# A change to a kernel

A Trainium2 kernel in raw Bass. Each change is traced through the code before it is run; then its result is given, and at the end why.

## The inputs

From the reference program:

~~~python
D_MODEL = 1024
BATCH = 1
SEQ = 1024
DEPTH = 2
N_MIXERS = 2
EPS = 1e-6
A_HEADS = 8
A_HEAD_DIM = D_MODEL // A_HEADS
A_KEY_DIM = A_HEADS * A_HEAD_DIM
A_VAL_DIM = A_HEADS * A_HEAD_DIM
A_QKV_DIM = 2 * A_KEY_DIM + A_VAL_DIM
A_IN_DIM = A_QKV_DIM + A_VAL_DIM + 2 * A_HEADS
CONV_WIDTH = 4
CHUNK = 64
B_HEADS = 8
B_HEAD_DIM = D_MODEL // B_HEADS
B_WIDTH = B_HEADS * B_HEAD_DIM
B_IN_DIM = 4 * B_WIDTH
Q_BLOCK = 128
N_A_LAYERS = (DEPTH + 1) // 2
N_B_LAYERS = DEPTH // 2
kernel_name = 'hybrid_gated_deltanet_stick_breaking'
_drawn_inputs = setup_inputs
def setup_inputs(seed: int = 0) -> dict:
    key = jax.random.key(seed)
    ks = jax.random.split(key, 14)
    f32 = jnp.float32
    x = jax.random.normal(ks[0], (BATCH, SEQ, D_MODEL), f32)
    norm_w = 1.0 + 0.02 * jax.random.normal(ks[1], (DEPTH, D_MODEL), f32)
    a_w_in = jax.random.normal(ks[2], (N_A_LAYERS, D_MODEL, A_IN_DIM), f32) * D_MODEL ** -0.5
    a_conv_w = jax.random.normal(ks[3], (N_A_LAYERS, CONV_WIDTH, A_QKV_DIM), f32) * CONV_WIDTH ** -0.5
    a_a_log = jnp.log(jax.random.uniform(ks[4], (N_A_LAYERS, A_HEADS), f32, 1.0, 16.0))
    dt = jnp.exp(jax.random.uniform(ks[5], (N_A_LAYERS, A_HEADS), f32, np.log(1e-3), np.log(1e-1)))
    a_dt_bias = dt + jnp.log(-jnp.expm1(-dt))
    a_o_norm = 1.0 + 0.02 * jax.random.normal(ks[6], (N_A_LAYERS, A_HEAD_DIM), f32)
    a_w_out = jax.random.normal(ks[7], (N_A_LAYERS, A_VAL_DIM, D_MODEL), f32) * A_VAL_DIM ** -0.5
    b_w_in = jax.random.normal(ks[8], (N_B_LAYERS, D_MODEL, B_IN_DIM), f32) * D_MODEL ** -0.5
    b_w_out = jax.random.normal(ks[9], (N_B_LAYERS, B_WIDTH, D_MODEL), f32) * B_WIDTH ** -0.5
    final_norm_w = 1.0 + 0.02 * jax.random.normal(ks[10], (D_MODEL,), f32)
    return {'x': x, 'norm_w': norm_w, 'a_w_in': a_w_in, 'a_conv_w': a_conv_w, 'a_a_log': a_a_log,
            'a_dt_bias': a_dt_bias, 'a_o_norm': a_o_norm, 'a_w_out': a_w_out,
            'b_w_in': b_w_in, 'b_w_out': b_w_out, 'final_norm_w': final_norm_w}
def setup_inputs(seed=0):
    import zlib
    import numpy as np
    out = dict(_drawn_inputs(seed))
    spreads = {}
    factors = {}
    for name, (base, spread) in spreads.items():
        noise = np.random.default_rng([zlib.crc32(name.encode()), seed]).standard_normal(out[name].shape)
        drawn = base * np.exp(spread * noise) if base else spread * noise
        out[name] = __import__('jax').numpy.asarray(drawn.astype(out[name].dtype))
    for name, factor in factors.items():
        out[name] = (out[name] * factor).astype(out[name].dtype)
    return out
~~~

## The kernel

This version passes the check below. Parts that the changes do not touch are left out, as marked.

~~~python
from contextlib import ExitStack
from math import log
import concourse.bass as bass
from concourse import mybir
ALU = mybir.AluOpType
ACT = mybir.ActivationFunctionType
F32 = mybir.dt.float32
F32R = mybir.dt.float32r
P = 128
D = 1024
T = 1024
KB = D // P
NC = T // P
# ... lines 14 to 47 left out
def build(nc, x, norm_w, a_w_in, a_conv_w, a_a_log, a_dt_bias, a_o_norm, a_w_out,
          b_w_in, b_w_out, final_norm_w, out):
    V, A, G, PE = nc.vector, nc.scalar, nc.gpsimd, nc.tensor
# ... lines 51 to 59 left out
    with ExitStack() as ctx:
# ... lines 61 to 64 left out
        psum = ctx.enter_context(nc.psum_tensor("psum", [P, 8, HALF], F32))
        u_hi = sb("u_hi", [P, KB, T], F32R)
# ... lines 67 to 69 left out
        u_lo = sb("u_lo", [P, KB, T], F32R)
# ... lines 71 to 78 left out
        w_hi = sb("w_hi", [P, 2, KB, P], F32R)
        w_lo = sb("w_lo", [P, 2, KB, P], F32R)
# ... lines 81 to 90 left out
        def xT(cb):
            return home[:, cb, :] if cb < HOME else late[:, cb - HOME, :]
# ... lines 93 to 135 left out
        after = sb("after", [P, P], F32R, delta_mem)
# ... lines 137 to 182 left out
        hi_done, lo_done = sem("hi_done"), sem("lo_done")
        proj_ready, proj_taken = sem("proj_ready"), sem("proj_taken")
# ... lines 185 to 232 left out
        inv_up = [sig(f"inv_up{g}", LEVELS - 1) for g in range(2)]
        small_const = sem("small_const")
        ks_ready = sig("ks_ready", NC - 1)
        rhs_done = sig("rhs_done", NC - 1)
        vn_ready = sig("vn_ready", NC)
        vn_done = sig("vn_done", NC)
        su_ready = sig("su_ready", NC - 1)
        state_done = sig("state_done", NC - 1)
        o_ready = sig("o_ready", 2)
        osq_done = sig("osq_done", 2)
        o_copied = sig("o_copied", 2)
        osum_ready = sig("osum_ready", 2)
        oln_done = sig("oln_done", 2)
        ors_ready = sig("ors_ready", 2)
        on_done = sig("on_done", 2)
        og_done = sig("og_done", 2)
        bqk_done = sig("bqk_done", 4)
        gn_done = sig("gn_done", 1)
        bg_done = sig("bg_done", 1)
        vt_ready = sig("vt_ready", 2)
        vt_done = sig("vt_done", 2)
        sc_ready = sig("sc_ready", NC)
        mask_done = sig("mask_done", NC)
        soft_a = sig("soft_a", NC)
        soft_b = sig("soft_b", NC)
        soft_c = sig("soft_c", NC)
        sp_done = sig("sp_done", NC)
        scan_done = sig("scan_done", NC)
        arg_done = sig("arg_done", NC)
        a_done = sig("a_done", NC)
        at_ready = sig("at_ready", 12)
        at_done = sig("at_done", 12)
        av_ready = sig("av_ready", NC)
        bo_done = sig("bo_done", 2, 1)
        block = ctx.enter_context(nc.Block())
        engines = 5
        def arrive(eng):
            eng.drain().then_inc(phase, 1)
        def all_arrived(eng, n):
            eng.wait_ge(phase, engines * n)
        B_COLS = (0, D, 3 * D, 2 * D)
        SEQ = ["gate"] + [(part, h) for h in range(2) for part in "qkv"]
# ... lines 275 to 288 stand in the diff
        def heads_of(key):
            return EARLY if key[0] == "early" else 2 if key[0] == "last" else KB
        def tiles(t, key):
            slot = NUMBER[key] % 2
            if key[0] == "last":
                return t[:, slot].rearrange("p (k c) m -> p k (c m)", k=2)
            return t[:, slot, 0:heads_of(key)]
        def load_w(eng, key, src):
            n = NUMBER[key]
            if n >= 2:
                eng.wait_ge(lo_done, n - 1)
            eng.dma_start(tiles(w_raw, key), src).then_inc(w_in[n % 2], 16)
        def split_hi(key):
            n = NUMBER[key]
            A.wait_ge(w_in[n % 2], (n // 2 + 1) * 16)
            if key in (("out", 0), ("out", 1)):
                A.wait_ge(pair_ready, FACTORS)
            elif n >= 2:
                A.wait_ge(proj_ready, FREED[SEQ[n - 2]])
            A.activation(tiles(w_hi, key), tiles(w_raw, key), ACT.Copy).then_inc(hi_done, 1)
        def split_lo(key):
            G.wait_ge(hi_done, NUMBER[key] + 1)
            G.tensor_tensor(tiles(w_lo, key), tiles(w_raw, key), tiles(w_hi, key).bitcast(F32),
                            ALU.subtract).then_inc(lo_done, 1)
        def after_next(key):
            return SEQ[NUMBER[key] + 2]
        U_ROUND = {"gate": 0, ("out", 0): 1}
        BY_K = ("gate", ("z", H - 1), ("early", 0), ("out", 0))
        def products(key, first, last):
            n, by_k, ks = NUMBER[key], key in BY_K, heads_of(key)
            for m in range(first, last):
                if by_k:
                    k, half, part = m // 6, m % 6 // 3, m % 3
                else:
                    half, k, part = m // (3 * ks), m % (3 * ks) // 3, m % 3
                if m == 0:
                    PE.wait_ge(lo_done, n + 1)
                if k == 0 and part == 0 and n > 0:
                    PE.wait_ge(proj_taken, FIRST[key] + half - 1)
                if key == ("out", 0) and k == 0 and part == 0:
                    PE.wait_ge(pair_dve, 5 * (PAIRS - 1) - half)
                if key in U_ROUND and half == 0 and part == 0:
# ... lines 331 to 333 left out
                mm = PE.matmul(psum[:, half], (w_hi, w_hi, w_lo)[part][:, n % 2, k],
                               (u_hi, u_lo, u_hi)[part][:, k, half * HALF:(half + 1) * HALF],
                               start=k == 0 and part == 0, stop=k == ks - 1 and part == 2)
                if k == ks - 1 and part == 2:
                    mm.then_inc(proj_ready, 1)
                elif key == ("z", H - 1) and half == 1 and part == 2:
                    mm.then_inc(u_free, 1)
        def last_group(i):
            half, cb, key = i // KB, i % KB, ("last", i % KB // 4)
            PE.wait_ge(lo_done, NUMBER[key] + 1)
            PE.wait_ge(proj_taken, LAST_GROUP + i - 1)
            PE.wait_ge(ol_lo, 3 + half)
            c = slice(cb % 4 * P, (cb % 4 + 1) * P)
            for k in range(2):
                for part in range(3):
                    mm = PE.matmul(psum[:, i % 2], tiles((w_hi, w_hi, w_lo)[part], key)[:, k, c],
                                   (u_hi, u_lo, u_hi)[part][:, EARLY + k, half * HALF:(half + 1) * HALF],
                                   start=k == 0 and part == 0, stop=k == 1 and part == 2)
            mm.then_inc(proj_ready, 1)
# ... lines 353 to 361 left out
        def ring(t, f):
            slot = (f // 2 + NUMBER["last", 0]) % 2
# ... lines 364 to 367 left out
        def late_square(cb):
            return sq[:, cb % 2, half_range(cb // 2 % 2)]
# ... lines 370 to 381 left out
        def factor_hi(f):
            if f < 4:
                A.wait_ge(pair_in[0], 32)
                A.wait_ge(proj_ready, LAST_GROUP + KB + (f // 2 + 1) * KB // 2)
# ... lines 386 to 391 left out
            A.activation(ring(w_hi, f), left(f), ACT.Copy).then_inc(s_hi, 1)
# ... lines 393 to 401 left out
        def factor_lo(f):
            G.wait_ge(s_hi, f + 1)
            G.tensor_tensor(ring(w_lo, f), left(f), ring(w_hi, f).bitcast(F32), ALU.subtract).then_inc(s_lo, 1)
# ... lines 405 to 415 left out
        def plain_products(first, last):
            for m in range(first, last):
                g, k, part = m // MMS, m % MMS // 3, m % 3
                name = (("p1", "p2"), ("b12", "p3"))[g // 2][k // HALF_KB]
                if k == 0 and part == 0:
                    PE.wait_ge(s_lo, 2 * (g % 2) + 2)
                    if g < 2:
                        PE.wait_ge(proj_taken, LAST_GROUP + 2 * KB - 1 + g)
                    else:
                        PE.wait_ge(pair_act, g - 1)
                if part == 0:
                    PE.wait_ge(ub_lo_dve, LO_DVE.index((name, k % HALF_KB)) + 1)
                mm = PE.matmul(psum[:, g % 2], ring((w_hi, w_hi, w_lo)[part], 2 * (g % 2) + k // HALF_KB)[:, k % HALF_KB],
                               right(*((u_hi, t_hi), (u_lo, t_lo), (u_hi, t_hi))[part], name, k % HALF_KB),
                               start=k == 0 and part == 0, stop=k == KB - 1 and part == 2)
                if k == KB - 1 and part == 2:
                    mm.then_inc(pair_ready, 1)
        def pair_products(p, first, last):
            for m in range(first, last):
                g, j, part = m // GROUP, m % GROUP // 3, m % 3
                name, f = ORDER[g], first_of(p) + g
                if j == 0 and part == 0:
                    PE.wait_ge(s_lo, f + 1)
                    if name in ("p2", "p5"):
                        PE.wait_ge(pair_act, 2 * p + (3 if name == "p2" else 4))
                    elif name in ("p7", "p4", "p3"):
                        PE.wait_ge(pair_dve, 5 * p - 5 + {"p7": 1, "p4": 2, "p3": 3}[name])
                    elif p > 1:
                        PE.wait_ge(pair_dve, 5 * p - 5 - (1 if name == "p1" else 0))
                    else:
                        PE.wait_ge(pair_act, 3 if name == "p1" else 4)
                if p == 1 and part == 0:
                    if (name, j) in LO_DVE:
                        PE.wait_ge(ub_lo_dve, LO_DVE.index((name, j)) + 1)
                    else:
                        PE.wait_ge(ub_lo_pool, LO_POOL.index((name, j)) + 1)
                mm = PE.matmul(pair_bank(p, name), ring((w_hi, w_hi, w_lo)[part], f)[:, j],
                               right(*((u_hi, t_hi), (u_lo, t_lo), (u_hi, t_hi))[part], name, j),
                               start=name in STARTS and j == 0 and part == 0, stop=j == KB // 2 - 1 and part == 2,
                               skip_group_check=name not in STARTS)
                if j == KB // 2 - 1 and part == 2:
                    mm.then_inc(pair_ready, 1)
        def tail_products(key, g, cols, ks):
            n = NUMBER[key]
            for k in ks:
                for part in range(3):
                    mm = PE.matmul(psum[:, (g - FIRST["out", 0]) % 2, 0:cols.stop - cols.start],
                                   (w_hi, w_hi, w_lo)[part][:, n % 2, k], (u_hi, u_lo, u_hi)[part][:, k, cols],
                                   start=k == 0 and part == 0, stop=k == KB - 1 and part == 2)
# ... lines 465 to 472 stand in the diff
            return [sum(fill[:s + 1]) for s in range(len(fill))]
        FILLS = {-1: ([(part, 1) for part in "qkv"], 0, [n * 3 // 4 for n in in_all(SLOT_FILL)])}
        for t in range(H - 2):
            FILLS[t] = ([("z", t)] + [(part, t + 2) for part in "qkv"], 0, in_all(SLOT_FILL))
        ENDING = [("z", H - 2), ("z", H - 1)] + [("early", cb) for cb in range(KB)]
        FILLS[H - 2] = (ENDING, 0, in_all(FILL_6))
        FILLS[H - 1] = (ENDING, sum(FILL_6), [sum(FILL_6) + n for n in in_all(FILL_7)])
        assert FILLS[H - 1][2][-1] == sum(6 * heads_of(key) for key in ENDING)
        def fill_range(t, s):
            blocks, begin, ends = FILLS[t]
            return blocks, ends[s - 1] if s else begin, ends[s]
        def fill(t, s):
            blocks, first, last = fill_range(t, s)
            for key in blocks:
                size = 6 * heads_of(key)
                lo, hi = max(first, 0), min(last, size)
                if lo < hi:
                    products(key, lo, hi)
                first, last = first - size, last - size
        def ended(t, s):
            blocks, first, last = fill_range(t, s)
            ends = []
            for key in blocks:
                size = 6 * heads_of(key)
                for half, end in enumerate((size - 3 if key in BY_K else size // 2, size)):
                    if first < end <= last:
                        ends.append((key, half))
                first, last = first - size, last - size
            return ends
        def blocks_ended(t, s):
            return [key for key, half in ended(t, s) if half == 1]
        def corners(n):
            return psum[0:SIDE, n, 0:4 * SIDE].rearrange("p (i c) -> p i c", i=4)
        def half_range(half):
            return slice(half * HALF, (half + 1) * HALF)
        STEP_AT = [sum(sum(STEP_FILL, ())[:n]) for n in range(2 * NC + 1)]
        class Fill:
            def __init__(self, run, unit):
                self.run, self.unit, self.done = run, unit, 0
            def to(self, products_before):
                while self.run is not None and self.done + self.unit <= products_before:
                    self.run(self.done // self.unit)
                    self.done += self.unit
        Q_BLOCKS = list(range(NC - 1, -1, -1))
# ... lines 517 to 530 left out
        def _(sp):
# ... lines 532 to 548 left out
            for k in range(HOME, KB):
                sp.dma_start(resid[0, k], xT(k)).then_inc(res_out, 16)
# ... lines 551 to 558 left out
            def store_o(t, half):
                og_done.wait(sp, t, half + 1)
                sp.dma_start(o_rows[t, :, half_range(half)], o_nrm[:, :]).then_inc(o_out[half], 16)
            def load_next(key):
                load_w(sp, key, wao_v[:, 0:EARLY, key[1] * P:(key[1] + 1) * P] if key[0] == "early" else of_a(key))
            for t in range(-1, H - 2):
                n = NUMBER["v", t + 2]
# ... lines 566 to 585 left out
            for k in range(HOME, KB):
                sp.dma_start(xT(k), resid[0, k]).then_inc(late_in, 16)
            for cb in range(HOME + 1, KB):
                load_next(("early", cb))
            for i in range(2):
                load_w(sp, ("last", i), wao_v[:, EARLY:H, i * HALF:(i + 1) * HALF])
            def load_pair(p):
                if p == 0:
                    sp.wait_ge(lo_done, NUMBER["last", 1] + 1)
# ... lines 595 to 601 left out
            def store_b(h, part_no):
                half = 1 - part_no
                bo_done.wait(sp, h, part_no + 1)
                sp.dma_start(b_rows[h][:, half_range(half)], o_row[:, h % 2, half_range(half)]).then_inc(o_out[h % 2], 16)
            load_pair(0)
            load_pair(1)
            for k in range(KB):
                sp.wait_ge(proj_taken, LAST_GROUP + KB + k + 1)
                sp.dma_start(resid[1, k], xT(k)).then_inc(res_out, 16)
# ... lines 611 to 624 left out
            for key in TAIL[2:4]:
# ... lines 626 to 628 left out
            for k in (0, 1):
                sp.dma_start(xT(k), resid[1, k]).then_inc(x_in[k], 16)
            all_arrived(sp, 2)
            for k in range(2, KB):
                sp.dma_start(xT(k), resid[1, k]).then_inc(x_in[k], 16)
            for key in TAIL[4:]:
                load_w(sp, key, wbo_v[:, :, key[1] * P:(key[1] + 1) * P])
                if key == TAIL[5]:
# ... lines 637 to 644 left out
        def _(pool):
# ... lines 646 to 669 left out
            def levels(first, last, n):
                for l in range(first, last):
# ... lines 672 to 717 left out
            def early_lo(k):
                pool.wait_ge(oe_hi, k + 1)
                G.tensor_tensor(u_lo[:, k, :], o_raw[:, k, :], u_hi[:, k, :].bitcast(F32),
# ... lines 721 to 750 left out
            def add_b_squares():
                for cb in range(1, KB):
# ... lines 753 to 755 left out
                    r = half_range(0)
                    G.tensor_tensor(acc[:, r], acc[:, r], sq[:, cb % 2, r], ALU.add).then_inc(b_acc, 1)
            def input_lo(name, first=0, last=HALF_KB):
                for j in range(first, last):
                    pool.wait_ge(ub_hi, HI_ORDER.index((name, j)) + 1)
                    src = b12[:, j] if name == "p4" else right(o_raw, t_raw, name, j)
                    G.tensor_tensor(right(u_lo, t_lo, name, j), src, right(u_hi, t_hi, name, j).bitcast(F32),
# ... lines 763 to 800 left out
            for key in TAIL[2:]:
                split_lo(key)
        @block.scalar
        def _(act):
            def square(rnd, cb):
                if cb >= 3:
                    acc_done.wait(act, rnd, cb - 2)
                A.activation(acc[:, :] if cb == 0 else sq[:, cb % 2], xT(cb), ACT.Square
                             ).then_inc(sq_done.handle, 1)
            def input_hi(name, j):
                dst, src, scale = right(u_hi, t_hi, name, j), right(o_raw, t_raw, name, j), 1.0
                if name in ("p1", "p2", "p3"):
                    cb = j if name == "p1" else HALF_KB + j
                    if cb >= EARLY:
                        act.wait_ge(proj_ready, LAST_GROUP + KB * (1 if name == "p2" else 2))
                    src = xT(cb)[:, half_range(1 if name == "p3" else 0)]
# ... lines 817 to 826 left out
            def scaled_b12(j):
                A.activation(b12[:, j], xT(j)[:, half_range(1)], ACT.Copy,
                             scale=cols[:, NORM_COL + KB + j:NORM_COL + KB + j + 1]).then_inc(b12_done, 1)
            def b_square(cb):
                r = half_range(0)
                if cb >= 3:
                    act.wait_ge(b_acc, cb - 2)
                A.activation(acc[:, r] if cb == 0 else sq[:, cb % 2, r], xT(cb)[:, r], ACT.Square).then_inc(b_sq, 1)
            def b_square_late(cb):
# ... lines 836 to 839 left out
                A.activation(late_square(cb), xT(cb)[:, half_range(1)], ACT.Square).then_inc(b_sq, 1)
            def u_upper(rnd, cb):
                col = NORM_COL + KB * rnd + cb
                A.activation(u_hi[:, cb, :], xT(cb), ACT.Copy, scale=cols[:, col:col + 1]
# ... lines 844 to 849 left out
            def output_upper(k):
                if k < H - 1:
                    act.wait_ge(o_back[k], 32 if k < EARLY else 16)
                A.activation(u_hi[:, k, :], o_raw[:, k, :], ACT.Copy).then_inc(u_hi_done, 1)
            def take(key, half, dst):
                act.wait_ge(proj_ready, FIRST[key] + half + 1)
                A.activation(dst, psum[:, half], ACT.Copy).then_inc(proj_taken, 1)
            A.preload_act_table_set(LN_EXP)
            def transposed(cb):
                if cb % 2 == 0:
                    for half in range(2):
                        act.wait_ge(xt_ready, 2 * cb + half + 1)
                        A.activation(xT(cb)[:, half_range(half)], psum[:, (2 * cb + half) % 6 + 2],
# ... lines 863 to 877 left out
            for half in range(2):
                take("gate", half, gate_T[:, half_range(half)])
# ... lines 880 to 916 left out
            def silu_vz(t):
# ... lines 918 to 920 left out
                if t >= 0:
                    act.wait_ge(proj_taken, FIRST["z", t] + 2)
# ... lines 923 to 939 left out
            def late_hi(t, half):
                og_done.wait(act, t, half + 1)
                A.activation(u_hi[:, t, half_range(half)], o_raw[:, t, half_range(half)], ACT.Copy
                             ).then_inc(ol_hi, 1)
            def early_hi(k):
                act.wait_ge(o_back[k], 16)
                A.activation(u_hi[:, k, :], o_raw[:, k, :], ACT.Copy).then_inc(oe_hi, 1)
# ... lines 947 to 957 left out
            def prepare(h, s):
# ... lines 959 to 969 left out
                if s == 2:
                    for n, (dst, bk) in enumerate(((flat(decT[:, c]), 6), (eg, 4))):
                        args_ready.wait(act, h, n + 1)
                        A.activation(dst, banks(bk), ACT.Exp).then_inc(dec_ready.handle, 1)
# ... lines 974 to 1021 left out
            for i in range(2 * KB):
# ... lines 1023 to 1026 left out
                act.wait_ge(proj_taken, LAST_GROUP + i + 1)
# ... lines 1028 to 1042 left out
            def take_plain(g):
                act.wait_ge(pair_ready, g + 1)
                A.activation(b_raw[:, g % 2, half_range(g // 2)], psum[:, g % 2], ACT.Copy).then_inc(pair_act, 1)
            def take_pair(p, name):
                first = 0 if p % 2 == 0 else 2
                n, dst = (1, b_raw[:, first + 1]) if name == "p1" else (2, b_raw[:, first])
# ... lines 1049 to 1056 left out
                A.activation(dst[:, half_range(0)], pair_bank(p, name), ACT.Copy).then_inc(pair_act, 1)
# ... lines 1058 to 1091 left out
            def softplus(h, s, last_weights=False):
                w, slot, bk = (Q_BLOCKS[s] + 1) * P, s % 2, 2 + 2 * (s % 2)
                mask_done.wait(act, h, s + 1)
                A.activation(soft[:, slot, 0:w], banks(bk)[:, 0:w], ACT.Abs).then_inc(soft_a.handle, 1)
# ... lines 1096 to 1107 left out
                        ended_pair(14 * h + 10)
                    fill.to(STEP_AT[2 * s])
                    if not follow and s == 0:
                        split_hi(("out", 0))
                    if s + 2 < NC:
                        softplus(h, s + 2)
                    elif follow:
                        softplus(h + 1, s + 2 - NC, s == NC - 2)
                    if not follow and s == 0:
                        split_hi(("out", 1))
                    fill.to(STEP_AT[2 * s + 1])
                    if s == 1:
                        gn_done.wait(act, h, 1)
                        bo_done.wait(act, h - 1, 2)
                        A.activation(b_g[:, :], b_raw[:, 2], ACT.Silu).then_inc(bg_done.handle, 1)
                        A.preload_act_table_set(LN_EXP)
                    if not follow and s < H - 1:
                        output_upper(s)
                fill.to(2 * PAIR - GROUP)
            softplus(0, 0)
            for f in range(6, 10):
                ended_pair(f)
            softplus(0, 1)
            for h in range(H - 1):
                attend(h, True)
            attend(H - 1, False)
            arrive(act)
            all_arrived(act, 2)
            output_upper(H - 1)
            def inverse_rms_of_tokens(n):
                act.wait_ge(fin_ready, n + 1)
                if n > 0:
                    act.wait_ge(fin_sum, n)
                A.activation(sq[:, 0], banks(FIN_BANKS[n]), ACT.Square,
                             accum_out=fin_s[:, n, 0:1]).then_inc(fin_sum, 1)
                act.wait_ge(fin_sum, n + 1)
                A.activation(fin_s[:, n, 1:2], fin_s[:, n, 0:1], ACT.Ln, bias=eps_d[:, 0:1], scale=1.0 / D
                             ).then_inc(fin_ln, 1)
                act.wait_ge(fin_ln, n + 1)
                A.activation(fin_s[:, n, 1:2], fin_s[:, n, 1:2], ACT.Exp, scale=-0.5).then_inc(fin_rs, 1)
            for j in range(2, len(TAIL)):
# ... lines 1149 to 1155 stand in the diff
            def u_lower(rnd, cb):
                col = NORM_COL + KB * rnd + cb
                dve.wait_ge(u_hi_done, KB * rnd + cb + 1)
                V.scalar_tensor_tensor(out=u_lo[:, cb, :], in0=xT(cb), scalar=cols[:, col:col + 1],
                                       in1=u_hi[:, cb, :].bitcast(F32), op0=ALU.mult, op1=ALU.subtract
                                       ).then_inc(u_lo_done, 1)
            def input_lo(name, j):
                dst, hi = right(u_lo, t_lo, name, j), right(u_hi, t_hi, name, j).bitcast(F32)
                dve.wait_ge(ub_hi, HI_ORDER.index((name, j)) + 1)
                if name in ("p6", "b12"):
                    V.tensor_tensor(dst, b12[:, j] if name == "b12" else right(o_raw, t_raw, name, j), hi, ALU.subtract).then_inc(ub_lo_dve, 1)
                else:
                    cb = j if name == "p1" else HALF_KB + j
                    col = NORM_COL + KB + cb
                    V.scalar_tensor_tensor(out=dst, in0=xT(cb)[:, half_range(1 if name == "p3" else 0)],
                                           scalar=cols[:, col:col + 1], in1=hi, op0=ALU.mult, op1=ALU.subtract
                                           ).then_inc(ub_lo_dve, 1)
            def difference_t1(j):
                dve.wait_ge(b12_done, j + 1)
                dve.wait_ge(col_done, 1)
                V.scalar_tensor_tensor(out=right(o_raw, t_raw, "p5", j), in0=xT(j)[:, half_range(0)],
                                       scalar=minus_col[:, j:j + 1], in1=b12[:, j], op0=ALU.mult, op1=ALU.add
                                       ).then_inc(t_made, 1)
            def sums_t(j):
                low_col, high_col = NORM_COL + KB + j, NORM_COL + KB + HALF_KB + j
                t3, t2, t4 = right(o_raw, t_raw, "p7", j), right(o_raw, t_raw, "p6", j), b12[:, j]
                n = HALF_KB + 3 * j
                dve.wait_ge(b12_done, j + 1)
                dve.wait_ge(proj_taken, LAST_GROUP + KB + HALF_KB + j + 1)
                V.scalar_tensor_tensor(out=t3, in0=xT(HALF_KB + j)[:, half_range(1)],
                                       scalar=cols[:, high_col:high_col + 1], in1=b12[:, j],
                                       op0=ALU.mult, op1=ALU.subtract).then_inc(t_made, 1)
                dve.wait_ge(t_made, n + 1)
                V.scalar_tensor_tensor(out=t2, in0=xT(j)[:, half_range(0)], scalar=cols[:, low_col:low_col + 1],
                                       in1=t3, op0=ALU.mult, op1=ALU.add).then_inc(t_made, 1)
                dve.wait_ge(t_made, n + 2)
                V.scalar_tensor_tensor(out=t4, in0=xT(HALF_KB + j)[:, half_range(0)],
                                       scalar=cols[:, high_col:high_col + 1], in1=t2,
                                       op0=ALU.mult, op1=ALU.subtract).then_inc(t_made, 1)
            def take_pair(p, name):
                first = 0 if p % 2 == 0 else 2
                one, two = b_raw[:, first], b_raw[:, first + 1]
                before, after_half = half_range(0), half_range(1)
# ... lines 1199 to 1216 left out
            def output_lower(k):
                dve.wait_ge(u_hi_done, KB + k + 1)
                V.tensor_tensor(u_lo[:, k, :], o_raw[:, k, :], u_hi[:, k, :].bitcast(F32),
# ... lines 1220 to 1229 left out
            def transposed(cb):
                if cb % 2 == 1:
                    for half in range(2):
                        dve.wait_ge(xt_ready, 2 * cb + half + 1)
                        V.tensor_copy(xT(cb)[:, half_range(half)],
# ... lines 1235 to 1276 left out
            def conv_tap(h, tap_no):
# ... lines 1278 to 1280 left out
                if w == 0:
# ... lines 1282 to 1287 left out
                    dve.wait_ge(proj_taken, FIRST["qkv"[s], h] + 2)
# ... lines 1289 to 1293 left out
            def take_a(key, half):
# ... lines 1295 to 1309 left out
                dve.wait_ge(proj_ready, FIRST[key] + half + 1)
                V.tensor_tensor(raw[:, slot, 3 + half * HALF:3 + (half + 1) * HALF], psum[:, half],
                                rsb[:, half_range(half)], ALU.mult).then_inc(proj_taken, 1)
            def add_output(cb, group, first_late):
                half = (group - FIRST["early", 0]) % 2 if group < LAST_GROUP else (group - LAST_GROUP) // KB
                if cb >= HOME:
                    dve.wait_ge(late_in, first_late)
                dve.wait_ge(proj_ready, group + 1)
                V.tensor_tensor(xT(cb)[:, half_range(half)], psum[:, group % 2], xT(cb)[:, half_range(half)], ALU.add
                                ).then_inc(proj_taken, 1)
            def take(key, half):
                if key[0] == "early":
                    add_output(key[1], FIRST[key] + half, 16 * (KB - HOME))
                else:
                    take_a(key, half)
            def late_lo(t, half, n):
                dve.wait_ge(ol_hi, n)
                V.tensor_tensor(u_lo[:, t, half_range(half)], o_raw[:, t, half_range(half)],
                                u_hi[:, t, half_range(half)].bitcast(F32), ALU.subtract
# ... lines 1329 to 1337 left out
            def norm_o(t, half):
# ... lines 1339 to 1344 left out
                if t >= EARLY:
                    dve.wait_ge(proj_ready, FIRST["z", H - 1] + 2)
                    dst = o_raw[:, t, half_range(half)]
                V.tensor_tensor(dst, o_nrm[:, :], z_s[:, half_range(half)], ALU.mult).then_inc(og_done.handle, 1)
# ... lines 1349 to 1524 left out
            def softplus_sum(h, s):
                w, slot, bk = (Q_BLOCKS[s] + 1) * P, s % 2, 2 + 2 * (s % 2)
                soft_c.wait(dve, h, s + 1)
                V.scalar_tensor_tensor(out=soft[:, slot, 0:w], in0=banks(bk)[:, 0:w], scalar=0.0,
# ... lines 1529 to 1536 left out
            def exponent(h, s):
                w, slot, bk = (Q_BLOCKS[s] + 1) * P, s % 2, 2 + 2 * (s % 2)
                scan_done.wait(dve, h, s + 1)
                V.tensor_tensor(stick[:, slot, 0:w], banks(bk)[:, 0:w], stick[:, slot, 0:w],
# ... lines 1541 to 1586 left out
                        mask(h, s + 2)
                        if s == 5:
                            scale_qk(h + 1, slice(0, P))
                    else:
                        mask(h + 1, s + 2 - NC)
                    if s == NC - 1:
                        fill.to(STEP_AT[2 * s + 1] - GROUP)
                        copy_aT(h, s, 0)
                    scan(*ahead)
                    if s == 0:
                        scale_v(h, 0)
                    if s < NC - 1:
                        copy_aT(h, s, 0)
                    exponent(*ahead)
                    fill.to(STEP_AT[2 * s + 1])
                    copy_aT(h, s, 1)
                    if s == 0:
                        scale_v(h, 1)
                    if s == 4:
                        gate_out(h, 0)
                gate_out(h, 1)
                fill.to(2 * PAIR - GROUP)
            dve.sem_inc(bo_done.handle, 2)
            dve.wait_ge(res_out, 16 * (KB - HOME + KB))
            dve.wait_ge(nrs_done, 2)
            for part in (slice(0, 2 * P), slice(2 * P, T)):
                scale_qk(0, part)
            ended_pair(5)
            dve.wait_ge(consts, CONSTS_A + 2)
            mask(0, 0)
            ended_pair(7)
            rms_by_tokens(1)
            softplus_sum(0, 0)
            ended_pair(8)
            scan(0, 0)
            ended_pair(9)
            exponent(0, 0)
            mask(0, 1)
            dve.wait_ge(rst_done, 2)
            for h in range(H - 1):
                attend(h, True)
            attend(H - 1, False)
# ... lines 1629 to 1639 stand in the diff
                    dve.wait_ge(fin_in, 16)
                dve.wait_ge(fin_rs, n + 1)
                if n >= 4:
                    dve.wait_ge(out_done[n % 4], 16 * (n // 4))
# ... lines 1644 to 1652 stand in the diff
            for i in range(2):
                g = FIRST[TAIL[-1]] + i
# ... lines 1655 to 1660 stand in the diff
        def _(pe):
            def block_sum(rnd):
                acc_done.wait(pe, rnd, KB - 1)
                pe.wait_ge(consts_d, 2)
                for half in range(2):
                    mm = PE.matmul(psum[:, 2 + half], ones[:, :], acc[:, half * HALF:(half + 1) * HALF],
                                   start=True, stop=True)
                mm.then_inc(nsum_ready, 1)
            def rms_to_tokens(rnd):
                pe.wait_ge(nrs_done, rnd + 1)
                for n in range(NC):
                    mm = PE.matmul(psum[:, 5, n:n + 1], rsb[:, n * P:(n + 1) * P], ident[:, 0:1],
                                   start=True, stop=True)
                mm.then_inc(rst_ready, 1)
            pe.wait_ge(consts, 2)
            pe.wait_ge(par_in, 48)
            PE.transpose(psum[:, 0, 0:P], rows[:, :], ident[:, :]).then_inc(cols_ready, 1)
            pe.wait_ge(cols_done, 1)
            for cb in range(KB):
                pe.wait_ge(x_in[cb], 16)
                for half in range(2):
                    n = 2 * cb + half
                    if n >= 6:
                        m = n - 6
                        pe.wait_ge((xt_act, xt_dve)[m // 2 % 2], 2 * (m // 4) + m % 2 + 1)
                    for i in range(4):
                        mm = PE.transpose(psum[:, n % 6 + 2, i * P:(i + 1) * P],
                                          x_stage[:, 4 * half + i, cb * P:(cb + 1) * P], ident[:, :])
                    mm.then_inc(xt_ready, 1)
                if cb >= 3:
                    products("gate", 6 * (cb - 3), 6 * (cb - 2))
            products("gate", 6 * (KB - 3), 6 * KB)
            pe.wait_ge(xt_act, KB)
            pe.wait_ge(xt_dve, KB)
            block_sum(0)
            arrive(pe)
            products(("q", 0), 0, MMS)
            rms_to_tokens(0)
            pe.wait_ge(proj_taken, 2)
            for n in range(NC):
                mm = PE.transpose(gate_bank[:, n, :], gate_T[:, n * P:(n + 1) * P], ident[:, :])
            mm.then_inc(gate_pe, 1)
# ... lines 1703 to 1757 left out
            def prepare(h, s):
                c = h % 2
                if s == 0:
# ... lines 1761 to 1764 left out
                    for n in range(2):
                        sq_ready.wait(pe, h, n + 1)
                        for half in range(2):
                            mm = PE.matmul(psum[:, 4 + 2 * n + half], ones[:, :], sq_kq[n][:, half_range(half)],
                                           start=True, stop=True)
                        mm.then_inc(sums_ready.handle, 1)
                if s == 2:
                    sum_in.wait(pe, h, 2)
                    ln_done.wait(pe, h, 2)
                    for mask, bk in ((after[:, :], 6), (ones_r[:, :], 4)):
                        for half in range(2):
                            for i in range(2):
                                mm = PE.matmul(bank(bk + half), mask, half_of(sumT[:, i], half),
# ... lines 1778 to 1784 left out
                if s == 4:
                    norm_done.wait(pe, h, 2)
                    for half in range(2):
                        if half == 1:
                            dec_ready.wait(pe, h, 3)
                        for src, bk in ((kT, (6, 4)[half]), (qT, (7, 5)[half])):
                            for i in range(4):
                                n = 4 * half + i
                                mm = PE.matmul(psum[:, bk, i * P:(i + 1) * P], kT[:, c, n, :], src[:, c, n, :],
# ... lines 1794 to 1859 left out
            def late_squares(first, last):
                for cb in range(first, last):
                    pe.wait_ge(b_sq, KB + cb + 1)
                    PE.matmul(psum[:, 3], ones[:, :], late_square(cb), start=cb == 0, stop=cb == KB - 1).then_inc(b_sum, 1)
                if last == KB:
                    PE.matmul(psum[:, 2], ones[:, :], acc[:, half_range(0)], start=True, stop=True).then_inc(nsum_ready, 1)
# ... lines 1866 to 1871 left out
            def project(h, first, last):
                for p in range(2):
                    lo, hi = max(first - PAIR * p, 0), min(last - PAIR * p, PAIR)
                    if lo < hi:
                        pair_products(2 * h + p, lo, hi)
            def scores(h, s):
                w, bk, qb = (Q_BLOCKS[s] + 1) * P, 2 + 2 * (s % 2), Q_BLOCKS[s]
                for c in range(0, w, HALF):
                    n = min(HALF, w - c)
                    mm = PE.matmul(psum[:, bk + c // HALF, 0:n], b_q[:, qb * P:(qb + 1) * P],
# ... lines 1882 to 1895 left out
            def weigh(h, s):
                qb = Q_BLOCKS[s]
                t = slice(qb % 4 * P, (qb % 4 + 1) * P)
                at_done.wait(pe, h, sum(gs <= s for gs, _ in GROUPS))
                if s == 0:
                    vt_done.wait(pe, h, 2)
                elif s == 4:
                    bo_done.wait(pe, h, 1)
                for blk in range(qb + 1):
                    mm = PE.matmul(psum[:, 7, t], b_v[:, blk, :], aT[:, s % 2, blk],
                                   start=blk == 0, stop=blk == qb)
                mm.then_inc(av_ready.handle, 1)
            def transpose_v(h, half):
                if half == 0:
                    pe.wait_ge(pair_act, 4 * h + 5)
                    pe.wait_ge(pair_dve, 10 * h + 4)
                    bo_done.wait(pe, h - 1, 2)
                else:
                    vt_done.wait(pe, h, 1)
                for i in range(4):
                    n = 4 * half + i
                    mm = PE.transpose(psum[:, 7, i * P:(i + 1) * P],
                                      b_raw[:, 3, n * P:(n + 1) * P], ident[:, :])
                mm.then_inc(vt_ready.handle, 1)
            def attend(h, follow):
                fill = Fill(None if not follow else lambda m: project(h + 1, m, m + 1), 1)
                for s in range(NC):
                    middle, step_end = STEP_AT[2 * s + 1:2 * s + 3]
                    if s + 2 < NC:
                        arg_done.wait(pe, h, s + 1)
                        scores(h, s + 2)
                    elif follow:
                        if s + 2 == NC:
                            bqk_done.wait(pe, h + 1, 4)
                        arg_done.wait(pe, h, s + 1)
                        scores(h + 1, s + 2 - NC)
                    if s == 0:
                        fill.to(FIRST_FILL)
                        transpose_v(h, 0)
                    transpose_a(h, s, 0)
                    if s >= 1:
# ... lines 1937 to 1942 stand in the diff
                    transpose_a(h, s, 1)
                    if s == NC - 1:
                        weigh(h, s)
                    fill.to(step_end)
            bqk_done.wait(pe, 0, 4)
            scores(0, 0)
            pair_products(1, 2 * GROUP, 4 * GROUP)
            rms_to_tokens(1)
            pair_products(1, 4 * GROUP, 6 * GROUP)
            pe.wait_ge(rst_done, 2)
            scores(0, 1)
            pair_products(1, 6 * GROUP, PAIR)
# ... lines 1955 to 1966 stand in the diff
                    pe.wait_ge(fin_done, {3: 1, 4: 2, 5: 3, 7: 4}[n])
                for cb in range(KB):
                    mm = PE.transpose(psum[:, FIN_BANKS[n] + cb // 4, cb % 4 * P:(cb % 4 + 1) * P],
# ... lines 1970 to 1976 stand in the diff
            key, g = TAIL[-1], FIRST[TAIL[-1]]
            pe.wait_ge(lo_done, NUMBER[key] + 1)
            pe.wait_ge(proj_taken, g - 1)
            tail_products(key, g, QUARTERS[0], range(KB)).then_inc(proj_ready, 1)
            pe.wait_ge(proj_taken, g)
            tail_products(key, g + 1, QUARTERS[1], range(KB // 2))
            transpose_tokens(4)
            tail_products(key, g + 1, QUARTERS[1], range(KB // 2, KB)).then_inc(proj_ready, 1)
            for n in range(5, NC):
                transpose_tokens(n)
_INS = ["x", "norm_w", "a_w_in", "a_conv_w", "a_a_log", "a_dt_bias", "a_o_norm", "a_w_out",
        "b_w_in", "b_w_out", "final_norm_w"]
def kernel(**inputs):
    import numpy as np
    import concourse.bacc as bacc
    from concourse.bass_utils import run_bass_kernel_spmd
    nc = bacc.Bacc("TRN2", target_bir_lowering=False, num_devices=1, dynamic_dma_scratch_size=1024)
    arrays, args = {}, []
    for name in _INS:
        a = np.ascontiguousarray(inputs[name])
        arrays[f"in_{name}"] = a
        args.append(nc.dram_tensor(f"in_{name}", a.shape, mybir.dt.from_np(a.dtype), kind="ExternalInput").ap())
    out = nc.dram_tensor("out", inputs["x"].shape, F32, kind="ExternalOutput").ap()
    build(nc, *args, out)
    r = run_bass_kernel_spmd(nc, [arrays], core_ids=[0])
    return r.results[0]["out"]
~~~

## The check

Each version is built for the chip and then run in the instruction-level simulator with its race detector on. The run must end, and the outputs must be finite and agree with the reference within bounds. A version can fail by a data race, a semaphore race, a deadlock, NaN or inf, wrong values, a read of memory that it has not written, or a refusal by the build. The simulator fills memory that was never written with NaN and refuses most reads of bytes that still belong to an earlier tile.

## Change 1, to the kernel above

~~~diff
--- before.py
+++ after.py
@@ -275,14 +275,14 @@
         for t in range(H):
             SEQ += [("z", t)] + ([(part, t + 2) for part in "qkv"] if t + 2 < H else [])
         SEQ += [("early", cb) for cb in range(KB)] + [("last", i) for i in range(2)]
-        TAIL = [("out", cb) for cb in range(KB)] + [("again", cb) for cb in range(1, KB)]
+        TAIL = [("out", cb) for cb in range(KB)] + [("again", cb) for cb in range(2, KB)]
         SEQ += TAIL
         NUMBER = {key: n for n, key in enumerate(SEQ)}
         FIRST, FREED = {}, {}
         n_groups = 0
         for key in SEQ:
             FIRST[key] = n_groups
-            n_groups += 8 if key[0] == "last" else 1 if key in TAIL[1:-1] else 2
+            n_groups += 8 if key[0] == "last" else 1 if key in TAIL[2:-1] else 2
             FREED[key] = n_groups
         FREED["last", 0] -= 4
         LAST_GROUP = FIRST["last", 0]
@@ -465,8 +465,20 @@
             return mm
         def tail_group(key):
             PE.wait_ge(lo_done, NUMBER[key] + 1)
-            PE.wait_ge(proj_taken, FIRST[key] - 1)
+            PE.wait_ge(proj_taken, FIRST["out", 0] + key[1] - 1 if key in TAIL[2:4] else FIRST[key] - 1)
             tail_products(key, FIRST[key], half_range(int(key[0] == "again")), range(KB)).then_inc(proj_ready, 1)
+        SECOND_BANKS = (3, 5)
+        SECOND_AT = ((0, 2), (2, 4), (4, 5), (5, 6), (6, 7))
+        def second_block(half, first, last):
+            if first == 0:
+                PE.wait_ge(lo_done, NUMBER["out", 1] + 1)
+            for k in range(first, last):
+                for part in range(3):
+                    mm = PE.matmul(psum[:, SECOND_BANKS[half]], (w_hi, w_hi, w_lo)[part][:, NUMBER["out", 1] % 2, k],
+                                   (u_hi, u_lo, u_hi)[part][:, k, half_range(half)],
+                                   start=k == 0 and part == 0, stop=k == KB - 1 and part == 2)
+            if last == KB:
+                mm.then_inc(proj_ready, 1)
         QUARTERS = [slice(HALF + i * 2 * P, HALF + (i + 1) * 2 * P) for i in range(2)]
         FIN_BEHIND = {TAIL[9 + n]: n for n in range(4)}
         def in_all(fill):
@@ -1149,7 +1161,7 @@
                 split_hi(TAIL[j])
                 if TAIL[j - 2] in FIN_BEHIND:
                     inverse_rms_of_tokens(FIN_BEHIND[TAIL[j - 2]])
-            for n in range(4, NC):
+            for n in range(3, NC):
                 inverse_rms_of_tokens(n)
         @block.vector
         def _(dve):
@@ -1629,11 +1641,12 @@
             arrive(dve)
             all_arrived(dve, 2)
             def add_block(key, half):
-                cb, g = key[1], FIRST[key] + (half if key == ("out", 0) else 0)
+                cb, g = key[1], FIRST[key] + (half if key in TAIL[:2] else 0)
                 if half == 0:
                     dve.wait_ge(x_in[cb], 32)
                 dve.wait_ge(proj_ready, g + 1)
-                V.tensor_tensor(xT(cb)[:, half_range(half)], psum[:, (g - FIRST["out", 0]) % 2],
+                bk = SECOND_BANKS[half] if key == TAIL[1] else (g - FIRST["out", 0]) % 2
+                V.tensor_tensor(xT(cb)[:, half_range(half)], psum[:, bk],
                                 xT(cb)[:, half_range(half)], ALU.add).then_inc(proj_taken, 1)
             def normalise(n):
                 if n == 0:
@@ -1644,9 +1657,10 @@
                 V.scalar_tensor_tensor(out=fin_o[:, n % 4], in0=banks(FIN_BANKS[n]), scalar=fin_s[:, n, 1:2],
                                        in1=fin_w[:, :], op0=ALU.mult, op1=ALU.mult).then_inc(fin_done, 1)
             output_lower(H - 1)
-            for half in range(2):
-                add_block(("out", 0), half)
-            for j in range(1, len(TAIL) - 1):
+            for key in TAIL[:2]:
+                for half in range(2):
+                    add_block(key, half)
+            for j in range(2, len(TAIL) - 1):
                 add_block(TAIL[j], int(TAIL[j][0] == "again"))
                 if TAIL[j - 1] in FIN_BEHIND:
                     normalise(FIN_BEHIND[TAIL[j - 1]])
@@ -1655,6 +1669,8 @@
                 dve.wait_ge(proj_ready, g + 1)
                 V.tensor_tensor(xT(KB - 1)[:, QUARTERS[i]], psum[:, (g - FIRST["out", 0]) % 2, 0:2 * P],
                                 xT(KB - 1)[:, QUARTERS[i]], ALU.add).then_inc(proj_taken, 1)
+                if i == 0:
+                    normalise(3)
             for n in range(4, NC):
                 normalise(n)
         @block.tensor
@@ -1937,6 +1953,8 @@
                         weigh(h, s - 1)
                     if not follow and s >= 1:
                         products(("out", 0), 6 * s - 6, 6 * s)
+                        if s >= 3:
+                            second_block(0, *SECOND_AT[s - 3])
                     fill.to(middle)
                     if s == 0:
                         transpose_v(h, 1)
@@ -1955,12 +1973,15 @@
             for h in range(H - 1):
                 attend(h, True)
             attend(H - 1, False)
+            second_block(1, 0, KB - 1)
             bo_done.wait(pe, H - 1, 2)
             arrive(pe)
             products(("out", 0), 6 * KB - 6, 6 * KB)
+            for half in range(2):
+                second_block(half, KB - 1, KB)
             def transpose_tokens(n):
                 if n == 0:
-                    pe.wait_ge(proj_taken, FIRST["again", 1])
+                    pe.wait_ge(proj_taken, FIRST["again", 2])
                 elif n in (4, 6):
                     pe.wait_ge(proj_taken, n_groups - (n == 4))
                 if n in (3, 4, 5, 7):
@@ -1970,7 +1991,7 @@
                                       xT(cb)[:, n * P:(n + 1) * P], ident[:, :])
                 mm.then_inc(fin_ready, 1)
             all_arrived(pe, 2)
-            for key in TAIL[1:-1]:
+            for key in TAIL[2:-1]:
                 tail_group(key)
                 if key in FIN_BEHIND:
                     transpose_tokens(FIN_BEHIND[key])
~~~

### Trace

1. The hunks in order, with D=T=1024, KB=8, HALF=512:
- `TAIL` loses `("again", 1)` and has 14 keys. `("out", 1)` now owns two groups.
- `tail_group` gets another `proj_taken` threshold for `TAIL[2:4]`. The new `second_block` writes PSUM banks 3 and 5.
- ACT: the closing `inverse_rms_of_tokens` loop starts at 3.
- DVE `add_block`: both halves for `TAIL[:2]`, reading banks 3/5 for out1.
- DVE loop: the four early adds, then j from 2. `normalise(3)` moves between the two quarter adds.
- PE `attend`: `second_block(0, ...)` at s>=3. After the last attend comes `second_block(1, 0, 7)`, then k=7 of both halves after `arrive`.
- `transpose_tokens(0)` waits on `FIRST["again", 2]`, and the tail loop is `TAIL[2:-1]`.

2. Numbering. Let F = `FIRST["out", 0]`. out0 has F, F+1; out1 F+2, F+3; out2 F+4; out3 F+5; out7 F+9; again2 F+10; again6 F+14; again7 F+15 and F+16. `n_groups` = F+17, the same as before (2+13+2). PE signals in this order: out0's two groups end in `products(("out", 0), 42, 48)`, giving F+1 and F+2. Then `second_block(0, 7, 8)` gives F+3 and `second_block(1, 7, 8)` gives F+4. DVE waits `g + 1` with g = F+2, F+3 for out1. The counts agree.

3. Does every k get multiplied once? For half 0, `SECOND_AT[s - 3]` at s=3..7 gives (0,2),(2,4),(4,5),(5,6),(6,7), then (7,8): k=0..7. Half 1 gets 0..6, then 7. `start` falls at k=0 part 0 and `stop` at k=7 part 2, once per bank. The Trainium skill's PSUM page says a first matmul clears bits over the written bank's quadrants only. The groups open in banks 0, 1, 3 and 5 therefore leave one another alone.

4. Are `u_hi`/`u_lo` ready when read? `products(("out", 0), 6*s-6, 6*s)` covers k=s-1 just before. At s=3, k=0,1 are read with 0..2 already consumed by out0; at s=5, k=4 with s-1=4; at s=7, k=6 with s-1=6. The wait itself is inside the omitted lines of the `key in U_ROUND and half == 0 and part == 0` branch, once per k, and out0 reads both halves of that k behind it. PE issues these later reads after it, so they inherit it. k=7 of out1 follows out0's k=7.

5. Weights of out1. `second_block` waits `lo_done >= NUMBER["out", 1] + 1` when `first == 0`, for both halves. ACT issues `split_hi(("out", 1))` at s==0 of the last attend, behind `pair_ready >= FACTORS`, so the ring factors in that slot have been consumed. Could Pool's `split_lo` of out1 stand after Pool's second barrier, leaving PE stuck before `arrive(pe)`? The Pool lines are omitted. The printed tail starts at `TAIL[2:]`, so out1 comes earlier, but its position against the barrier is not visible. No printed line shows a cycle.

6. When is the out1 slot overwritten? `split_hi(out3)` waits `FREED[out1]` = F+4, signalled by the last matmul of `second_block(1, 7, 8)`. `split_hi(out2)` waits `FREED[out0]` = F+2 and writes out0's slot. Raw buffer: `load_w(out3)` waits `lo_done >= NUMBER[out1] + 1`. Matmuls complete in program order by the skill's TensorE page, so F+4 also covers half 0.

7. Bank 3 against attention. `scores` takes `bk = 2 + 2*(s % 2)` with w = 1024, 896, 768, 640, 512, 384, 256, 128. Bank 3 holds scores at s=0 and 2. Bank 5 holds them at s=1 and 3 (w=640 spills 128 columns). For s>=4, w<=512 stays in bank 2 or 4. `exponent(2)` reads bank 3. PE at s=2 waited arg_done 3, and at s=3 `arg_done.wait(pe, h, s + 1)` = 4 precedes `scores(h, 5)` and the first new matmul. Earlier ACT reads (`softplus`) and DVE reads (`softplus_sum`) lie ahead of `exponent` in its chain of waits, so arg_done covers them. Bank 5 is written after the attend, behind arg_done >= 4. `weigh` and `transpose_v` use bank 7 and out0 banks 0 and 1. The bank of `transpose_a` is in omitted lines. No printed access meets bank 3 or 5 then.

8. The lower thresholds in `tail_group`. out2: `F + 2 - 1` = F+1; its bank is (F+4-F)%2 = 0, previously out0 half 0, whose add raises the count to F+1. out3: F+2 and bank 1, previously out0 half 1, taken at F+2. out4: `FIRST - 1` = F+5, bank 0, out2's add makes F+5. again7: quarter 0 waits F+14, bank 1, last held by again5 (F+13); quarter 1 waits F+15, bank 0, last held by again6. Every bank is emptied first.

9. DVE operands: for out1, `SECOND_BANKS[half]` is 3 then 5, one PSUM input and one SBUF input, which is legal. `x_in[1] >= 32` is waited at half 0, and the load covers both halves. `again` keys 2..7 supply the remaining second halves. No block is added twice or missed.

10. Final banks. FIN_BEHIND = again3..again6 for n=0..3. Does `transpose_tokens(0)` overwrite an out1 result? It waits `proj_taken >= F+10`, after all adds of out0..out7, so banks 3 and 5 are already read and tokens 0..511 are complete. `transpose_tokens(4)` waits F+16, the quarter 0 add; 6 waits F+17.

11. Could the moved normalisation form a cycle? ACT: j=11 does n=0, j=12 n=1, j=13 n=2, then the loop from 3: eight in all, once each. DVE: n=0,1,2 after the adds of TAIL[10], TAIL[11], TAIL[12]; n=3 after quarter 0. `normalise(2)` needs ACT's n=2, behind `split_hi(TAIL[13])`, whose wait is FREED[TAIL[11]], already signalled when PE reaches TAIL[12]. `normalise(3)` needs `transpose_tokens(3)`, issued before the last key and waiting only for fin_done 1. `transpose_tokens(4)` needs fin_done 2 and F+16, both before `normalise(3)` on DVE. `transpose_tokens(5)` needs fin_done 3 and 7 needs 4; neither lies before anything that `normalise(3)` needs. The chain moves forward.

12. Barrier: `second_block(1, 0, 7)` before `arrive(pe)` needs only out1's weights and k<7 inputs. k=7 stays after `arrive`, where `output_upper(7)` and `output_lower(7)` can run.

13. Weighing: no printed line yields a fault. The riskiest new access is the write to bank 3 at s=3 of the last head; `arg_done.wait(pe, h, s + 1)` closes it. What remains open is in omitted lines: Pool's placement of out1's `split_lo` and the bank of `transpose_a`. The forecast is that the version passes.

Verdict before the run: it passes the check (chance of passing: 86 in 100).

### Result

The version passed the check. It also gave the right result on a Trainium2 chip.

## Why change 1 passed

A near version deadlocked:

~~~text
DeadlockException: Deadlock detected!
simulate(): machine quiescent with 25 timeline(s) still parked — deadlock:
  core 0 I-14272: parked on SemWait { wait: SyncWait { sync_type: semaphore, id: 165, ant_name: Some("fin_done"), wait_mode: sem_ge_imm, wait_value: Some(4), wait_reg: None }, receive_overhead_ns: 29 }
  core 0 I-14294: parked on SemWait { wait: SyncWait { sync_type: semaphore, id: 96, ant_name: Some("barrier_Pool_Activation_PE_DVE_SP_gather"), wait_mode: sem_ge_imm, wait_value: Some(4), wait_reg: None }, receive_overhead_ns: 8 }
[cut]
~~~

From that version to this one:

~~~diff
--- before.py
+++ after.py
@@ -1162,5 +1162,5 @@
                 if TAIL[j - 2] in FIN_BEHIND:
                     inverse_rms_of_tokens(FIN_BEHIND[TAIL[j - 2]])
-            for n in range(4, NC):
+            for n in range(3, NC):
                 inverse_rms_of_tokens(n)
         @block.vector
@@ -1670,4 +1670,6 @@
                 V.tensor_tensor(xT(KB - 1)[:, QUARTERS[i]], psum[:, (g - FIRST["out", 0]) % 2, 0:2 * P],
                                 xT(KB - 1)[:, QUARTERS[i]], ALU.add).then_inc(proj_taken, 1)
+                if i == 0:
+                    normalise(3)
             for n in range(4, NC):
                 normalise(n)
~~~

`FIN_BEHIND` still maps `TAIL[9]` to `TAIL[12]` onto n=0..3, but dropping `("again", 1)` leaves `TAIL` with 14 keys. ACT tests `TAIL[j - 2]` up to j=13, so it reaches only `TAIL[11]`. DVE tests `TAIL[j - 1]` up to j=12, which also ends at `TAIL[11]`. Both loops therefore serve n=0, 1 and 2, while PE, testing `key in FIN_BEHIND` itself, still transposes n=3. Token block 3 must be finished elsewhere.

ACT does this with `for n in range(3, NC)`, and DVE with `if i == 0:` / `normalise(3)`. At that place it can get its inputs without a cycle: `transpose_tokens(3)` precedes the last key on PE and needs only `fin_done` 1.

The near version kept `range(4, NC)` on ACT and had no `normalise(3)`. By the code, `fin_sum` then stops at 3, so ACT's n=4 waits at `act.wait_ge(fin_sum, n)` for 4, and DVE's `normalise(4)` waits for `fin_rs` 5. `fin_done` stays at 3, and `transpose_tokens(7)` on PE waits for 4. The printed wait of I-14272 on `fin_done` with `wait_value: Some(4)` fits this, though the message names no engine and left-out lines may hold other waits on `fin_done`. The parked barrier gather is likely a consequence. The deciding rule comes from the code: a threshold needs that many increments issued ahead of it.

The trace in hindsight. The forecast was right. Step 11 decided it: it recounted n=0, 1, 2 inside both loops, found n=3 in ACT's closing loop and after DVE's quarter 0, and showed that nothing `normalise(3)` needs waits for it. Step 5 left Pool's place for out1's `split_lo` open, and step 7 the bank of `transpose_a`; both rest on left-out lines. The run settles the first, since nothing hung. For the second, the simulator found no conflict and the chip gave the right result in its run, but the lines remain unprinted.

To carry over. When a change shortens a key list that loops on several engines index with different offsets, count on each engine which entries of a map keyed by fixed positions are still reached. Check that every entry that falls out is done once elsewhere, ahead of the waits that count it.
